# A change to a kernel

A Trainium2 kernel in raw Bass. Each change is traced through the code before it is run; then its result is given, and at the end why.

## The inputs

From the reference program:

~~~python
D_MODEL = 1024
BATCH = 1
SEQ = 256
DEPTH = 2
CHUNK = 64
Q_BLOCK = 128
N_A_LAYERS = DEPTH // 2
N_B_LAYERS = DEPTH - N_A_LAYERS
EPS = 1e-6
NEG = -1e30
A_HEADS = 16
A_HEAD_DIM = D_MODEL // A_HEADS
IDX_HEADS = 8
IDX_DIM = 64
TOPK_MAX = 256
A_IN_COLS = A_HEADS * A_HEAD_DIM + 2 * A_HEAD_DIM + IDX_HEADS * IDX_DIM + IDX_DIM + IDX_HEADS
N_BUCKETS = 32
MAX_DISTANCE = 128
B_HEADS = 16
QK_NOPE = 64
QK_ROPE = 32
QK_DIM = QK_NOPE + QK_ROPE
V_DIM = 64
KV_LORA = 256
Q_LORA = 384
ROPE_THETA = 10000.0
D_FF = 4 * D_MODEL
DEPTH_2 = 1
MLSTM_HEADS = 4
MLSTM_HEAD_DIM = D_MODEL // MLSTM_HEADS
MLSTM_WIDTH = MLSTM_HEADS * MLSTM_HEAD_DIM
MLSTM_CONV = 4
MLSTM_CHUNK = 128
ATTN_GROUPS = ((128, 1), (512, 4), (2048, 16))
ATTN_HEADS_PER_GROUP = 8
ATTN_HEAD_DIM = 64
ATTN_N_GROUPS = len(ATTN_GROUPS)
ATTN_HEADS = ATTN_N_GROUPS * ATTN_HEADS_PER_GROUP
ATTN_WIDTH = ATTN_HEADS * ATTN_HEAD_DIM
ATTN_OUT = ATTN_HEADS_PER_GROUP * ATTN_HEAD_DIM
ATTN_BLOCK = 128
def setup_inputs(seed=0):
    out = dict(first_inputs(seed))
    for name, value in second_inputs(seed + 1).items():
        if name != "x":
            out[name + "_2"] = value
    return out
def setup_inputs(seed=0):
    import zlib
    import numpy as np
    out = dict(_drawn_inputs(seed))
    spreads = {}
    factors = {'a_q_norm': 8.0,
     'a_k_norm': 8.0,
     'kv_norm': 8.0,
     'kv_lora_norm': 8.0,
     'k_norm': 8.0,
     'b_attn_norm': 8.0,
     'b_q_lora_norm': 8.0,
     'b_q_norm': 8.0,
     'norm_mix_g_2': 8.0,
     'conv_b_2': 200.0,
     'mlstm_norm_g_2': 47.006,
     'norm_ffn_g_2': 6.544,
     'rel_bias_2': 2.9,
     'norm_final_g_2': 20.171}
    for name, (base, spread) in spreads.items():
        noise = np.random.default_rng([zlib.crc32(name.encode()), seed]).standard_normal(out[name].shape)
        drawn = base * np.exp(spread * noise) if base else spread * noise
        out[name] = __import__('jax').numpy.asarray(drawn.astype(out[name].dtype))
    for name, factor in factors.items():
        out[name] = (out[name] * factor).astype(out[name].dtype)
    return out
~~~

## The kernel

This version passes the check below. Parts that the changes do not touch are left out, as marked.

~~~python
from contextlib import ExitStack
import math
import numpy as np
import concourse.bass as bass
from concourse import mybir
F32 = mybir.dt.float32
F32R = mybir.dt.float32r
BF16 = mybir.dt.bfloat16
ALU = mybir.AluOpType
ACT = mybir.ActivationFunctionType
AX = mybir.AxisListType.X
P = 128
SEQ = 256
NB = SEQ // P
D = 1024
KT = D // P
CHUNK = 64
EPS = 1e-6
# ... lines 19 to 24 left out
B_HEADS, NOPE, ROPE, V_DIM = 16, 64, 32, 64
QK_DIM = NOPE + ROPE
# ... lines 27 to 38 left out
V_LKV, V_LQ, V_ML, V_AQ, V_AK, V_BK, V_BQ, V_CB = 56, 58, 61, 69, 70, 71, 72, 73
# ... lines 40 to 81 left out
def program(nc, t):
# ... lines 83 to 87 left out
    with ctx:
# ... lines 89 to 110 left out
        st = sb("st", [P, 496])
# ... lines 112 to 115 left out
        with nc.sbuf_tensor("arena", [P, 20480], F32) as arena:
            pass
        down_split = sb("down_split", [P, 4 * 3584], F32R)
        psum = ctx.enter_context(nc.psum_tensor("psum", [P, 8, 512], F32))
# ... lines 120 to 123 left out
        def area(at, *dims, rows=P):
            n = int(np.prod(dims))
            v = arena[0:rows, at:at + n]
            if len(dims) == 2:
                v = v.rearrange("p (a b) -> p a b", b=dims[1])
            if len(dims) == 3:
                v = v.rearrange("p (a b c) -> p a b c", b=dims[1], c=dims[2])
            return v
# ... lines 132 to 134 left out
        done = {}
        def plan(name, events):
            s = sem(name)
            for n, e in enumerate(events):
                assert e not in done, e
                done[e] = (s, n + 1)
            return s
        chunks = []
        def add(name, loads, n, lo="pool", down=None):
# ... lines 144 to 282 left out
        full_sem = [sem(f"bank{b}_full") for b in range(8)]
        read_sem = [sem(f"bank{b}_read") for b in range(8)]
        uses = [0] * 8
        full, read, bank = {}, {}, {}
# ... lines 287 to 332 left out
        plan("a_input_scale_ready", ["A.rs"])
        plan("index_keys_doubled", ["A.kid"])
        plan("indexer_relu_ready", [f"A.relu{h}" for h in range(IDX_HEADS)])
        plan("a_mean_ready", ["A.k.ms", "A.q.ms0", "A.q.ms1"])
        plan("a_root_ready", ["A.k.sd", "A.q.sd0", "A.q.sd1"])
        plan("a_query_factor_ready", ["A.q.rs0", "A.q.rs1"])
# ... lines 339 to 348 left out
        plan("latent_low_ready", ["B.z0.lo", "B.z1.lo", "B.z2.lo"])
        plan("key_latent_copied", ["B.ckv0", "B.ckv1"])
# ... lines 351 to 365 stand in the diff
        plan("a_query_squares", [f"A.q.sq{j}{b}" for j in range(2) for b in range(NB)])
        plan("conv_ready", [f"C.conv{2 * j}" for j in range(8)])
# ... lines 368 to 415 left out
        A = {"q": area(0, NB, 1024), "sq": area(2048, NB, 1024), "qT": area(4096, KT, SEQ),
             "qiT": area(6144, 4, SEQ), "kiT": area(7168, SEQ), "kvw": area(7424, NB, 200),
             "kid": area(7824, NB, 128), "kdup": area(8080, NB, 128), "kT": area(8336, SEQ),
             "score": area(8592, NB, SEQ), "P": area(9104, 4, 384), "PT": area(10640, 2, 384),
             "o": area(12304, 4, 512), "toep": area(14352, 16, SEQ)}
        vrows = area(14352, 2, P)
        lrow_a, lrow_c = area(14608, 512, rows=16), area(19472, 512, rows=24)
        one_hot_a, one_hot_c = area(15632, 512, rows=32), area(18448, 512, rows=32)
        off_c = area(18960, 512, rows=24)
        casts = area(19984, 2, P)
        relb = area(20240, 64, rows=32)
        half_buf, sum_buf, sqr_buf = area(4096, 2, 512), area(5120, 512), area(5632, 512)
# ... lines 428 to 434 stand in the diff
             "hm": area(14344, NB, 1024),
             "acc": area(14344, 2, SEQ), "toep": area(16392, 2, GROUPS * SEQ),
             "gT": area(16392, 2, SEQ, rows=M_HEADS), "g": area(16904, 4, SEQ, rows=M_HEADS),
             "E": area(17928, 2, 384), "ST": area(19080, 2, 384),
             "va": area(6144, NB, 1536), "gate": area(10240, 16, SEQ), "P": area(17928, 2, 1152),
             "PT0": area(14344, 2, 768), "PT1": area(9216, 2, 384), "rd": area(15880, SEQ), "y": area(16136, SEQ),
             "junk": area(18696, SEQ),
             "pa": area(0, KT, SEQ), "m": area(2048, 2, 2 * SEQ)}
        neg_row = area(16904 + 2 * SEQ, SEQ + P, rows=M_HEADS)
        ones4 = area(18184, SEQ, rows=M_HEADS)
        down_hi = [down_split[:, 7168 * j:7168 * j + 3584] for j in range(2)]
        down_lo = [down_split[:, 7168 * j + 3584:7168 * j + 7168] for j in range(2)]
        wsum = area(14336, 4, 512)
        raw_bufs = [raw[0][:, :], raw[1][:, :], down_raw[:, 0:SLOT], area(16384, SLOT),
                    landing[:, 0:SLOT], landing[:, SLOT:2 * SLOT], down_raw[:, 0:SLOT],
                    area(11008, SLOT), area(13056, SLOT), area(15104, 1152)]
# ... lines 451 to 454 left out
        gate_buf, rs_row = area(18432, 512), area(18944, SEQ)
        fin_g = area(19456, D)
        scaled_part = raw[0][:, 0:1536].rearrange("p (a n) -> p a n", n=512)
        fin = area(10240, NB, D)
# ... lines 459 to 461 left out
        ss4, sd, rs, ms = st[:, 314:318], st[:, 2:4], st[:, 4:6], st[:, 0:2]
        spare = st[:, 320:321]
        hs, hd, hr = st[:, 8:40], st[:, 40:72], st[:, 72:104]
        mx, nmx, den, rden = st[:, 104:112], st[:, 112:120], st[:, 120:152], st[:, 152:184]
        gain_a, far = st[:, 184:192], st[:, 192:193]
        acol, ecol = st[:, 216:224], st[:, 224:232]
        mden, mrec, msum, mmu, mvar = (st[:, 232:240], st[:, 240:248], st[:, 248:256],
                                       st[:, 256:264], st[:, 264:272])
        mrstd = st[:, 272:280]
# ... lines 471 to 477 stand in the diff
        rs2 = st[:, 308:310]
        late_bank = {"M0": (7, 6, 0, 1), "M1": (7, 6, 0, 1), "F": (7, 5, 0, 1), "B": (7, 6, 5, 4), "C": (7, 6, 5, 4)}
# ... lines 480 to 485 left out
        def up2(ap, n):
            return ap.unsqueeze(2).to_broadcast([ap.shape[0], ap.shape[1], n])
        tab_loads = [(relb[:, 0:16], t["rel_bias"]), (one_hot_a, t["c_one_a"])]
        const_loads = [(relb[:, 16:40], t["rel_bias_2"]), (one_hot_c, t["c_one_c"]), (off_c, t["c_off_c"]),
                       (casts[:, 0, :], t["c_chunk_mask"]), (casts[:, 1, :], t["c_later"]),
                       (pick_row[:, :], t["c_pick"]), (rope[:, :, :], t["c_rope"]),
                       (ropeg[:, :], t["k_norm"][NOPE:QK_DIM].partition_broadcast(P)), (turn_tab[:, :], t["c_turn"]),
# ... lines 493 to 513 left out
        def _(pe):
            def open_bank(name, b):
# ... lines 516 to 518 left out
                bank[name], full[name], read[name] = b, (full_sem[b], uses[b]), (read_sem[b], uses[b])
# ... lines 520 to 522 left out
            def weights(c):
                pe.wait_ge(lo_sem[chunks[c]["lo"]], low[c])
# ... lines 525 to 696 left out
            def mlp(i):
# ... lines 698 to 702 left out
                def up_step(c, s_count, lo_count, j2, tiles=None):
                    pe.wait_ge(lo_sem[chunks[c]["lo"]], lo_count)
# ... lines 705 to 713 left out
                def down_step(c, h_count, lo_count, j3, start, last):
                    pe.wait_ge(lo_sem[chunks[c]["lo"]], lo_count)
# ... lines 716 to 747 left out
            def attention(L, logits, vcol, tag, between):
# ... lines 749 to 753 left out
                def outputs(h):
# ... lines 755 to 757 left out
                    wait_read(f"{L}.h{h}.T")
# ... lines 759 to 827 left out
            low_ready = norm_tile("A")
# ... lines 829 to 998 left out
            def queries_b(j, banks, between=None):
                c = index[f"uq{j}"]
                hi, lo = slot(c, 3, 384)
                weights(c)
                for blk, b in enumerate(banks):
                    out = open_bank(f"uq{j}.{blk}", b)
                    for k in range(3):
                        ins = three(out[:, 0:384], cqT[:, 0, k, blk * P:blk * P + P], cqT[:, 1, k, blk * P:blk * P + P],
                                    hi[:, k, :], lo[:, k, :], k == 0, k == 2)
                    close_bank(ins, f"uq{j}.{blk}")
                    if between and blk == 0:
                        between()
                chunk_done[c] = full[f"uq{j}.1"]
# ... lines 1012 to 1032 left out
            def keys_turned(us, banks):
                pe.wait_ge(*read[f"ukv{us[0] // 4}.3"])
                pe.wait_ge(*done[f"B.kr{us[0] // 4}"])
                for u, b in zip(us, banks):
                    heads_turned("k", u, b)
            def queries_turned(us, banks):
                for u, b in zip(us, banks):
                    wait_read(f"uq{u // 2}.1")
                    heads_turned("q", u, b)
            for nt in range(3):
                pe.wait_ge(*done[f"B.z{nt}.lo"])
            queries_b(0, (4, 5), latent_turned)
# ... lines 1045 to 1047 left out
            for blk in range(NB):
                for nt in range(3):
                    ins = nc.tensor.matmul(out[:, blk:blk + 1], B["zsq"][:, nt, blk * P:blk * P + P], ones_sq[:, 0:1],
# ... lines 1051 to 1053 left out
                wait_read(f"B.cT{k}")
            keys_values(0, (3, 6, 7, 2))
            keys_values(1, (0, 1, 4, 5))
# ... lines 1057 to 1066 stand in the diff
                    wait_read(f"B.kT{h // 2}")
                out = open_bank(f"B.h{h}.S", logit_bank[h % 4])
                for blk, c0, w in ((0, 0, 128), (1, 128, 256)):
                    nc.tensor.matmul(out[:, c0:c0 + w], B["qT"][:, h, blk * P:blk * P + P],
                                     B["kT"][:, h, 0:w], start=True, stop=False, skip_group_check=True)
                    ins = nc.tensor.matmul(out[:, c0 + w - P:c0 + w], ident_bf[:, :], chunk_mask[:, :],
                                           start=False, stop=True, skip_group_check=True)
# ... lines 1074 to 1093 stand in the diff
                late_transposes("C", "M1", half)
            def token_part(name, part, banks, ready=None):
                if part == 0:
# ... lines 1097 to 1218 left out
            def outputs_c(i):
                pair = (2 * i, 2 * i + 1)
                out = open_bank(f"C.y{i}", 0)
                for h in pair:
                    for s in range(3):
                        wait_read(f"C.h{h}.T{s}")
# ... lines 1225 to 1275 left out
            def wide_step(name, b, lo_count, free, tiles=None):
                c = index[f"ffn.{name}"]
                pe.wait_ge(lo_sem[chunks[c]["lo"]], lo_count)
# ... lines 1279 to 1322 left out
        def _(sp):
# ... lines 1324 to 1329 left out
            def freed(cs, r=None):
                users = [prev_raw[c] for c in cs]
                if chunks[users[0]]["down"]:
                    semaphore, values = down_low_raw, [whole_count(*chunks[x]["down"]) for x in users]
                else:
                    semaphore, values = lo_sem[chunks[users[0]]["lo"]], [low[x] for x in users]
# ... lines 1336 to 1421 left out
        def _(pool):
# ... lines 1423 to 1426 left out
            def run(ins, then=None):
                if then is None:
                    n_pool[0] += 1
                    then = (pool_step, n_pool[0])
                ins.then_inc(then[0], 1)
                pool.wait_ge(*then)
            T = nc.gpsimd.tensor_tensor
            def turn_tables():
                pool.wait_ge(s_const, 16 * N_CONST)
                for half in range(2):
                    g = ropeg[:, 16 * half:16 * half + 16].unsqueeze(1).to_broadcast([P, 8, 16])
                    v = rope[:, :, 64 * half:64 * half + 64].rearrange("p a (b d) -> p a b d", d=16)
                    for blk in range(NB):
                        run(T(v[:, blk, :, :], v[:, blk, :, :], g[:, 0:4, :], ALU.mult))
            def rotate_key():
                for blk in range(NB):
                    pool.wait_ge(*done[f"B.ckv{blk}"])
                for blk in range(NB):
                    parts = []
                    for half, name in ((0, "Ra"), (1, "Rb")):
# ... lines 1447 to 1467 stand in the diff
                    q = A["q"][:, blk, 512 * j:512 * j + 512].rearrange("p (h d) -> p h d", d=A_DIM)
                    run(nc.gpsimd.tensor_tensor(q, q, up2(hr[:, blk * 16 + 8 * j:blk * 16 + 8 * j + 8], A_DIM), ALU.mult),
                        done[f"A.qn{j}"] if blk else None)
            for c in range(NC):
                if chunks[c]["name"] in ("wo0", "wo1"):
                    scale_queries(int(chunks[c]["name"][2]))
                if chunks[c]["name"] == "dqb":
                    turn_tables()
                if chunks[c]["name"] == "ukv1":
# ... lines 1477 to 1487 stand in the diff
                n = chunks[c]["n"]
                pool.wait_ge(hi_sem, high[c])
                step = n // 4 if chunks[c]["name"][0:2] in ("dk", "uq", "uk", "bo") else n
                for at in range(0, n, step):
                    ins = T(wlo[split_of[c]][:, at:at + step], raw_bufs[raw_of[c]][:, at:at + step],
                            f(whi[split_of[c]][:, at:at + step]), ALU.subtract)
                ins.then_inc(lo_sem["pool"], 1)
            def add_part(j, b, half, op):
# ... lines 1496 to 1499 left out
                run(T(h, h, scaled_part[:, j, :], op), done[f"Z.p{b}{half}"])
# ... lines 1501 to 1510 left out
        def _(act):
            n_act = [0]
            def run(out, in_, func, then=None, **kw):
                ins = nc.scalar.activation(out, in_, func, **kw)
                if then is None:
                    n_act[0] += 1
                    then = (act_step, n_act[0])
                ins.then_inc(then[0], 1)
                act.wait_ge(*then)
            next_split = [0]
            def split_one(c, landed_value, done_pair):
# ... lines 1522 to 1525 left out
                nc.scalar.activation(whi[split_of[c]][:, 0:n], raw_bufs[raw_of[c]][:, 0:n], ACT.Copy).then_inc(hi_sem, 1)
            def split_static(c):
                split_one(c, landed[c], None if prev_split[c] is None else chunk_done[prev_split[c]])
            def down_high(s, p, loop=None, parts=("raw", "sum")):
# ... lines 1530 to 1532 left out
                if p == down_steps[s] - 1:
                    act.wait_ge(raw_sem[raw_of[c]], landed[c])
                    act.wait_ge(seven_done, sums_count(s, p - 2))
                    nc.scalar.activation(down_hi[p % 2][:, 0:SLOT], raw_bufs[raw_of[c]], ACT.Copy).then_inc(down_high_raw, 1)
                    return
                if "raw" in parts:
# ... lines 1539 to 1541 left out
                    nc.scalar.activation(down_hi[p % 2][:, 0:1536], raw_bufs[raw_of[c]][:, 512:SLOT],
                                         ACT.Copy).then_inc(down_high_raw, 1)
                if "sum" in parts:
                    act.wait_ge(down_sum, count(lambda x: 3 * sums_count(s, x)))
                    nc.scalar.activation(down_hi[p % 2][:, 1536:3584], wsum.rearrange("p a n -> p (a n)"),
                                         ACT.Copy).then_inc(down_high_sum, 1)
            def hidden_copy(s, p, loop=None):
# ... lines 1549 to 1555 left out
                nc.scalar.activation(hidden_hi[p % 2][:, v], hidden[:, v], ACT.Copy).then_inc(hidden_high, 1)
            def first_copy(n):
                act.wait_ge(*full[f"{n}.M1"])
                run(scaled_part[:, 0, :], psum[:, 4, :], ACT.Copy, done["Z.ws0"], scale=late_scale[:, 1:2])
                nc.scalar.activation(wsum[:, 0, :], psum[:, 4, :], ACT.Copy).then_inc(read[f"{n}.M1"][0], 1)
            def split_to(name_or_index):
                last = index[name_or_index] if isinstance(name_or_index, str) else name_or_index
                while next_split[0] <= min(last, NC - 1):
                    c = next_split[0]
                    if not chunks[c]["down"]:
                        split_static(c)
                    next_split[0] += 1
# ... lines 1568 to 1579 left out
            def final_norm():
                for b in range(NB):
# ... lines 1582 to 1585 left out
                    act.wait_ge(*done[f"Z.ms{b}"])
                    run(sd[:, b:b + 1], ss4[:, 2 * b + 1:2 * b + 2], ACT.Sqrt, done[f"Z.sd{b}"],
                        bias=ms[:, b:b + 1], scale=1.0 / D)
                act.wait_ge(*done["Z.rs1"])
# ... lines 1590 to 1592 left out
            def late_norm(n, tag, behind_high=None):
                for k in range(KT):
# ... lines 1595 to 1599 left out
                    nc.scalar.activation(xA[:, 0, k, :], psum[:, late_bank[n][2 * (k // 4) + k % 2], at:at + 256],
                                         ACT.Copy, scale=vec(gain_of[n][0] + k)).then_inc(done[f"{n}.hi{k}"][0], 1)
# ... lines 1602 to 1610 left out
            def mlp(i):
# ... lines 1612 to 1615 left out
                def step(u_count, sq_count, j2, j3, splits):
                    act.wait_ge(up_full, u_count)
                    nc.scalar.activation(half_buf[:, j2, :].rearrange("p (a b) -> p a b", b=SEQ),
                                         psum[:, 4 + 2 * j2:6 + 2 * j2, SEQ:512], ACT.Copy).then_inc(half_done, 1)
# ... lines 1620 to 1622 left out
                    nc.scalar.activation(xC[:, 1024 * j3:1024 * j3 + 512], sqr_buf, ACT.Copy).then_inc(hhi_done, 1)
# ... lines 1624 to 1654 left out
            for k in range(KT):
# ... lines 1656 to 1659 left out
                nc.scalar.activation(xA[:, 0, k, :], psum[:, k % 4, (k // 4) * 256:(k // 4) * 256 + 256], ACT.Copy,
                                     scale=gain_a[:, k:k + 1]).then_inc(done[f"A.hi{k}"][0], 1)
# ... lines 1662 to 1665 left out
            nc.scalar.activation(whi[0][:, 800:1600], raw[0][:, 800:1600], ACT.Copy).then_inc(hi_sem, 1)
# ... lines 1667 to 1669 left out
            nc.scalar.activation(whi[split_of[c]][:, 1024:SLOT], raw_bufs[raw_of[c]][:, 1024:SLOT], ACT.Copy).then_inc(hi_sem, 1)
# ... lines 1671 to 1677 left out
            act.wait_ge(*done["A.ms"])
# ... lines 1679 to 1691 left out
            act.wait_ge(*done["A.k.ms"])
# ... lines 1693 to 1710 left out
            def query_root(j):
                act.wait_ge(*done[f"A.q.ms{j}"])
# ... lines 1713 to 1717 left out
            act.wait_ge(*done["A.rs"])
# ... lines 1719 to 1731 left out
            def heads(L, tag, between, behind=0):
                split_at = {"A": {6: 1, 10: 2}, "B": {5: 0, 8: 1, 11: 2}}[L]
                for h in range(16):
# ... lines 1735 to 1738 left out
                    for blk, c0, w in ((0, 0, 128), (1, 128, 256)):
# ... lines 1740 to 1744 left out
                        else:
                            run(B["P"][:, h % 4, c0:c0 + w], psum[:, bank[f"B.h{h}.S"], c0:c0 + w], ACT.Exp,
                                read[f"B.h{h}.S"] if blk else None, bias=nmx[:, c:c + 1],
                                scale=hr[:, blk * 16 + h:blk * 16 + h + 1], accum_out=den[:, at:at + 1])
# ... lines 1749 to 1768 left out
            for g, (x, v) in enumerate(((xB, V_B), (xA, V_KV))):
                for k in range(KT):
# ... lines 1771 to 1777 left out
                    nc.scalar.activation(x[:, 0, k, :], psum[:, late_bank["B"][2 * (k // 4) + k % 2], at:at + 256],
                                         ACT.Copy, scale=vec(v + k)).then_inc(done[f"B.{'qk'[g]}hi{k}"][0], 1)
                    if g and k == 3:
                        split_to("dkvb")
            ckvT = xC[:, 0:1024].rearrange("p (s k n) -> p s k n", s=2, k=2)
            cqT = xC[:, 1024:2560].rearrange("p (s k n) -> p s k n", s=2, k=3)
            def latent_high(nt):
                act.wait_ge(*full[f"B.z{nt}"])
                run(cqT[:, 0, nt, :], psum[:, bank[f"B.z{nt}"], 0:SEQ], ACT.Copy, done[f"B.z{nt}.hi"], scale=vec(V_LQ + nt))
            def latent_square(nt):
                act.wait_ge(*done[f"B.z{nt}.lo"])
                run(B["zsq"][:, nt, :], psum[:, bank[f"B.z{nt}"], 0:SEQ], ACT.Square, read[f"B.z{nt}"])
            def input_square(b):
                for i in (2 * b, 2 * b + 1):
                    run(b_junk, hres[:, b, (i % 2) * 512:(i % 2) * 512 + 512],
                        ACT.Square, done[f"B.ss{b}"] if i % 2 else None, accum_out=ss4[:, i:i + 1])
            def copy_queries(j, blk):
# ... lines 1795 to 1802 stand in the diff
                name, blk = f"ukv{g}.{i}", i // 2
                act.wait_ge(*full[name])
                src = psum[:, bank[name], :].rearrange("p (h d) -> p h d", d=P)
                run(B["v"][:, blk, 512 * g + 256 * (i % 2):512 * g + 256 * (i % 2) + 256].rearrange("p (h d) -> p h d", d=V_DIM),
                    src[:, :, NOPE:P], ACT.Copy, scale=cks[:, blk:blk + 1])
# ... lines 1808 to 1816 stand in the diff
                    scale=vec(V_BK))
            for nt in range(3):
                latent_high(nt)
            split_to("uq0")
            for nt in range(3):
                latent_square(nt)
            split_to("ukv0")
            input_square(0)
            for blk in range(NB):
                act.wait_ge(*full[f"B.dkv{blk}"])
                run(B["ckv"][:, blk, :], psum[:, bank[f"B.dkv{blk}"], 0:288], ACT.Copy, done[f"B.ckv{blk}"])
            input_square(1)
            for k in range(2):
                act.wait_ge(*full[f"B.cT{k}"])
                run(ckvT[:, 0, k, :], psum[:, bank[f"B.cT{k}"], 0:SEQ], ACT.Copy, done[f"B.cT{k}.hi"], scale=vec(V_LKV + k))
            split_to("ukv1")
            act.wait_ge(*done["B.ckd"])
            run(ckroot, ckd, ACT.Sqrt, done["B.ckroot"])
            copy_queries(0, 0)
            copy_queries(0, 1)
            split_to("uq1")
            act.wait_ge(*done["B.cks"])
            for i in range(4):
                keys_values(0, i)
            split_to("uq2")
# ... lines 1842 to 1870 stand in the diff
            run(spare, ident[:, 0:1], ACT.Sqrt)
            late_norm("C", "M1")
            for b in range(NB):
                act.wait_ge(*done[f"C.ms{b}"])
                run(sd[:, b:b + 1], ms[:, b:b + 1], ACT.Sqrt, done[f"C.sd{b}"])
            split_to("vm1a")
            act.wait_ge(*full["C.rs"])
            run(row_scale, psum[:, bank["C.rs"], 0:SEQ], ACT.Copy, read["C.rs"])
# ... lines 1879 to 1920 left out
            def mlstm_tail(h):
# ... lines 1922 to 1927 left out
                for blk in range(NB):
                    run(C["junk"], C["hm"][:, blk, h * 256:h * 256 + 256],
                        ACT.Square, done["C.var"] if h == M_HEADS - 1 and blk else None,
                        bias=mmu[:, blk * 4 + h:blk * 4 + h + 1], accum_out=mvar[:, blk * 4 + h:blk * 4 + h + 1])
# ... lines 1932 to 2009 left out
            for b in range(NB):
                act.wait_ge(*done[f"F.ms{b}"])
                run(sd[:, b:b + 1], ms[:, b:b + 1], ACT.Sqrt, done[f"F.sd{b}"])
            split_to(c0 + 3)
            act.wait_ge(*full["F.rs"])
# ... lines 2015 to 2057 left out
        def _(dve):
            n_dve = [0]
            V = nc.vector
            def run(ins, then=None):
                if then is None:
                    n_dve[0] += 1
                    then = (dve_step, n_dve[0])
                ins.then_inc(then[0], 1)
                dve.wait_ge(*then)
# ... lines 2067 to 2145 left out
            def late_norm(n, tag, behind_low=None):
# ... lines 2147 to 2163 left out
                for b in range(NB):
                    if n != "F":
                        mean_square(n, b)
                    if n in ("C", "F"):
                        dve.wait_ge(*done[f"{n}.sd{b}"])
# ... lines 2169 to 2173 left out
            def final_norm():
# ... lines 2175 to 2178 left out
                def factor(b):
                    dve.wait_ge(*done[f"Z.sd{b}"])
# ... lines 2181 to 2261 left out
            dve.wait_ge(*done["A.sd"])
# ... lines 2263 to 2278 left out
            dve.wait_ge(*done["A.k.sd"])
# ... lines 2280 to 2305 left out
            def query_factor(j):
                dve.wait_ge(*done[f"A.q.sd{j}"])
# ... lines 2308 to 2321 left out
            def turned(L, h):
                S = A if L == "A" else B
                dve.wait_ge(*full[f"{L}.h{h}.T"])
                run(V.tensor_copy(S["PT"][:, h % 2, :], bk(f"{L}.h{h}.T", 0, 384)), read[f"{L}.h{h}.T"])
            def normed_out(L, g):
                S = A if L == "A" else B
                dve.wait_ge(*full[f"{L}.o{g}"])
                run(V.reciprocal(rden[:, g * 8:g * 8 + 8], den[:, g * 8:g * 8 + 8]))
                ins = V.tensor_tensor(S["o"][:, g, :].rearrange("p (h d) -> p h d", d=64),
                                      bk(f"{L}.o{g}", 0, 512).rearrange("p (h d) -> p h d", d=64),
                                      up2(rden[:, g * 8:g * 8 + 8], 64), ALU.mult)
# ... lines 2333 to 2337 left out
            def heads(L, row_min, between):
                for h in range(16):
                    if L == "B" and h == 0:
                        turned(L, 0)
                    if h < 13:
# ... lines 2343 to 2349 stand in the diff
                        normed_out(L, (h - 5) // 4)
                    if h == 12 or (h == 8 and L == "B"):
                        out_low(L, (h - 8) // 4)
# ... lines 2353 to 2358 left out
            def min_a(h):
                dve.wait_ge(*full[f"A.h{h}.S"])
                for blk, c0, w in ((0, 0, 128), (1, 128, 256)):
                    at = (h % 4) * 2 + blk
                    run(V.tensor_tensor_reduce(out=A["P"][:, h % 4, c0:c0 + w], in0=bk(f"A.h{h}.S", c0, c0 + w),
                                               in1=A["toep"][:, h, 256 - w:256], scale=1.0, scalar=3e38,
# ... lines 2365 to 2391 left out
                    V.scalar_tensor_tensor(x[:, 1, k, :], psum[:, late_bank["B"][b], at:at + 256], vec(v + k),
                                           f(x[:, 0, k, :]), ALU.mult, ALU.subtract).then_inc(
                        (done[f"B.{'qk'[g]}lo{k}"] if g == 0 or k % 4 < 2 else read[f"B.xT{b}"])[0], 1)
# ... lines 2395 to 2411 left out
                    run(V.tensor_tensor_reduce(out=B["lsq"][:, c0:c1], in0=src, in1=B["ckv"][:, blk, c0:c1], scale=1.0, scalar=0.0, op0=ALU.mult,
                                               op1=ALU.add, accum_out=sums[:, blk:blk + 1]),
                        read[f"B.dkv{blk}"] if c0 else None)
# ... lines 2415 to 2420 left out
            run(V.tensor_scalar(ms, ms, 1.0 / D, EPS, ALU.mult, ALU.add))
            run(V.reciprocal(rmean, ms))
            run(V.tensor_scalar(qbase, ms, EPS * QK_DIM * EPS, None, ALU.mult))
            run(V.tensor_scalar(ckd[:, 0:2], ms, EPS, None, ALU.mult))
# ... lines 2425 to 2427 left out
            run(V.scalar_tensor_tensor(qbase, bk("B.zz", 0, 2), EPS * QK_DIM / Q_LORA, qbase, ALU.mult, ALU.add), read["B.zz"])
            dve.wait_ge(*done["B.ckroot"])
# ... lines 2430 to 2448 stand in the diff
            def key_sums(g):
                for blk in range(NB):
# ... lines 2451 to 2467 stand in the diff
                    run(V.tensor_tensor(B["k"][:, blk, h0:h0 + 512].rearrange("p (h d) -> p h d", d=P)[:, :, 0:NOPE],
                                        bk(name, 0, 512).rearrange("p (h d) -> p h d", d=P)[:, :, 0:NOPE],
                                        up2(khr[:, c:c + 4], NOPE), ALU.mult), read[name])
            def queries_turned(u):
                dve.wait_ge(*full[f"B.qT{u}"])
                run(V.tensor_tensor(B["qT"][:, 2 * u:2 * u + 2, :], bk(f"B.qT{u}", 0, 512).rearrange("p (a b) -> p a b", b=SEQ),
                                    turn_tab[:, :].unsqueeze(1).to_broadcast([P, 2, SEQ]), ALU.mult), read[f"B.qT{u}"])
            def max_b(h):
                dve.wait_ge(*full[f"B.h{h}.S"])
                for blk, c0, w in ((0, 0, 128), (1, 128, 256)):
                    run(V.tensor_reduce(bk(f"B.h{h}.S", 384 + blk, 385 + blk), bk(f"B.h{h}.S", c0, c0 + w), AX, ALU.max))
                at = (h % 4) * 2
# ... lines 2480 to 2503 stand in the diff
            mlp(1, "bo")
            late_norm("C", "M1")
            run(V.memset(C["vm"][:, :, 256:257], 1.0), done["C.ones"])
            run(V.memset(ones4, 1.0))
            rows2 = row_scale.unsqueeze(1).to_broadcast([P, 2, SEQ])
# ... lines 2509 to 2541 left out
            dve.wait_ge(*read["C.rs"])
# ... lines 2543 to 2708 left out
            dve.wait_ge(*read["F.rs"])
# ... lines 2710 to 2713 left out
            def gate_scale(p, loop=None):
                dve.wait_ge(gu_full, count(lambda x: 2 * x + 1, p, loop))
                V.tensor_tensor(gate_buf.rearrange("p (a b) -> p a b", b=SEQ),
                                psum[:, (4, 5)[p] if p < 2 else 0, :].rearrange("p (a b) -> p a b", b=SEQ),
                                rs_row.unsqueeze(1).to_broadcast([P, 2, SEQ]), ALU.mult).then_inc(gate_scaled, 1)
# ... lines 2719 to 2786 left out
~~~

## The check

Each version is built for the chip and then run in the instruction-level simulator with its race detector on. The run must end, and the outputs must be finite and agree with the reference within bounds. A version can fail by a data race, a semaphore race, a deadlock, NaN or inf, wrong values, a read of memory that it has not written, or a refusal by the build. The simulator fills memory that was never written with NaN and refuses most reads of bytes that still belong to an earlier tile.

## Change 1, to the kernel above

~~~diff
--- before.py
+++ after.py
@@ -351,15 +351,14 @@
         plan("key_latent_summed", ["B.ckd"])
         plan("key_latent_root", ["B.ckroot"])
         plan("key_latent_scale", ["B.cks"])
-        plan("query_squares", [f"B.qsq{j}{b}" for j in range(3) for b in range(NB)])
-        plan("last_query_squares", [f"B.qsq3{b}" for b in range(NB)])
+        plan("query_squares", [f"B.qsq{j}{b}" for j in range(2) for b in range(NB)])
+        plan("last_query_squares", [f"B.qsq{j}{b}" for j in (2, 3) for b in range(NB)])
         plan("query_squares_summed", [f"B.qsum{j}{b}" for j in range(4) for b in range(NB)])
-        plan("query_sums_ready", ["B.q.ms"])
         plan("query_root_ready", ["B.q.sd"])
         plan("key_squares", [f"B.ksq{g}{i}" for g in range(2) for i in range(4)])
-        plan("key_sums_ready", ["B.k.ms0", "B.k.ms1"])
+        plan("key_squares_summed", [f"B.ksum{g}{b}" for g in range(2) for b in range(NB)])
         plan("key_root_ready", ["B.k.sd0", "B.k.sd1"])
-        plan("key_rope_factor", ["B.kfr0", "B.kfr1"])
+        plan("key_factor_ready", ["B.k.rs0", "B.k.rs1"])
         plan("key_rope_scaled", ["B.kr0", "B.kr1"])
         plan("key_rope_turned", ["B.R"])
         plan("turn_table_ready", ["B.turn"])
@@ -428,7 +427,7 @@
         B = {"k": area(0, NB, 2048), "q": area(4096, NB, 2048), "v": area(8192, NB, 1024),
              "kT": area(10240, 16, SEQ), "qT": area(14336, 16, SEQ), "ckv": area(18432, NB, 288),
              "R": area(19008, NB, 2 * ROPE), "Ra": area(19136, NB, 2 * ROPE), "Rb": area(19264, NB, 2 * ROPE),
-             "lsq": area(19392, 288), "zsq": area(10240, 3, SEQ), "ksq": area(16384, 2 * NB, 512), "qsq": area(19680, NB, 384), "lastsq": area(17408, NB, 384), "midsq": area(16384, NB, 384),
+             "lsq": area(19392, 288), "zsq": area(10240, 3, SEQ), "ksq": area(16384, 2 * NB, 512), "qsq": area(19680, NB, 384), "lastsq": area(17408, NB, 384), "midsq": area(16384, NB, 384), "nextsq": area(15104, NB, 384),
              "P": area(4096, 4, 384), "PT": area(6144, 2, 384), "o": area(0, 4, 512)}
         C = {"qa": area(0, 12, SEQ), "ka": area(3072, 12, SEQ), "qk": area(6144, 16, SEQ),
              "vm": area(10240, NB * M_HEADS, 257), "so": area(12296, NB, 1024),
@@ -471,7 +470,7 @@
         krs = st[:, 280:282]
         late_scale = st[:, 282:284]
         top8 = st[:, 288:296]
-        khs, khd, khr, kfr = st[:, 352:384], st[:, 384:416], st[:, 416:448], st[:, 448:480]
+        khs, khd, khr = st[:, 352:384], st[:, 384:416], st[:, 416:448]
         ckd, ckroot, cks = st[:, 480:484], st[:, 484:488], st[:, 488:490]
         rmean, kbase, qbase, csum = st[:, 490:492], st[:, 492:494], st[:, 494:496], st[:, 310:312]
         mx3 = st[:, 304:308]
@@ -1057,10 +1056,9 @@
             queries_b(1, (3, 6))
             keys_turned((0, 1), (7, 2))
             queries_b(2, (3, 6))
+            queries_b(3, (7, 2))
             keys_turned((2, 3), (0, 1))
-            queries_turned((0, 1), (4, 5))
-            queries_b(3, (7, 2))
-            queries_turned((2, 3), (3, 6))
+            queries_turned((0, 1, 2, 3), (4, 5, 3, 6))
             def logits_b(h):
                 if h % 2 == 0:
                     wait_read(f"B.qT{h // 2}")
@@ -1074,20 +1072,20 @@
                 close_bank(ins, f"B.h{h}.S")
             def between_b(i, part):
                 if (i, part) == (0, 2):
-                    keys_turned((7,), (1,))
+                    queries_turned((5,), (1,))
                 if (i, part) == (1, 2):
                     queries_turned((6,), (1,))
                 if (i, part) == (3, 1):
                     queries_turned((7,), (0,))
             pe.wait_ge(*done["cast"])
+            keys_turned((4, 5), (0, 1))
             logits_b(0)
-            keys_turned((4,), (0,))
+            keys_turned((6,), (7,))
             logits_b(1)
-            keys_turned((5, 6), (1, 7))
             logits_b(2)
             queries_turned((4,), (0,))
             logits_b(3)
-            queries_turned((5,), (1,))
+            keys_turned((7,), (1,))
             attention("B", logits_b, lambda s, h: B["v"][:, s, h * 64:h * 64 + 64], "bo", between_b)
             mlp(1)
             for half in range(2):
@@ -1447,21 +1445,22 @@
                         x = B["ckv"][:, blk, 256 + 16 * half:272 + 16 * half].unsqueeze(1).to_broadcast([P, 4, 16])
                         v = rope[:, blk, 64 * half:64 * half + 64].rearrange("p (b d) -> p b d", d=16)
                         run(T(B[name][:, blk, :].rearrange("p (b d) -> p b d", d=16), v, x, ALU.mult))
-                run(T(B["R"], B["Ra"], B["Rb"], ALU.add), done["B.R"])
+                run(T(B["R"], B["Ra"], B["Rb"], ALU.add))
+            def scale_rotated():
+                pool.wait_ge(*done["B.ckroot"])
+                run(T(B["R"], B["R"], up2(ckroot[:, 2:4], 2 * ROPE), ALU.mult), done["B.R"])
             def scale_key_rope(g):
-                pool.wait_ge(*done[f"B.kfr{g}"])
+                pool.wait_ge(*done[f"B.k.rs{g}"])
                 for blk in range(NB):
                     k = B["k"][:, blk, 1024 * g:1024 * g + 1024].rearrange("p (h d) -> p h d", d=P)[:, :, NOPE:P]
                     c = 16 * g + 8 * blk
-                    run(T(k, B["R"][:, blk:blk + 1, :].to_broadcast([P, 8, 64]), up2(kfr[:, c:c + 8], 64), ALU.mult),
+                    run(T(k, B["R"][:, blk:blk + 1, :].to_broadcast([P, 8, 64]), up2(khr[:, c:c + 8], 64), ALU.mult),
                         done[f"B.kr{g}"] if blk else None)
             def square_queries(j):
                 for blk in range(NB):
                     pool.wait_ge(*read[f"uq{j}.{blk}"])
-                    if j == 1:
-                        pool.wait_ge(*done[f"B.qsum0{blk}"])
                     q = B["q"][:, blk, 512 * j:512 * j + 512].rearrange("p (h d) -> p h d", d=P)[:, :, 0:QK_DIM]
-                    run(T(B["midsq" if j == 2 else "qsq"][:, blk, :].rearrange("p (h d) -> p h d", d=QK_DIM), q, q, ALU.mult), done[f"B.qsq{j}{blk}"])
+                    run(T(B["nextsq" if j else "qsq"][:, blk, :].rearrange("p (h d) -> p h d", d=QK_DIM), q, q, ALU.mult), done[f"B.qsq{j}{blk}"])
             def scale_queries(j):
                 pool.wait_ge(*done[f"A.q.rs{j}"])
                 for blk in range(NB):
@@ -1477,11 +1476,12 @@
                     rotate_key()
                 if chunks[c]["name"] == "uq1":
                     square_queries(0)
+                if chunks[c]["name"] == "uq2":
+                    scale_rotated()
                 if chunks[c]["name"] == "uq3":
                     scale_key_rope(0)
                 if chunks[c]["name"] == "bo0":
                     square_queries(1)
-                    square_queries(2)
                     scale_key_rope(1)
                 if chunks[c]["down"] or chunks[c]["lo"] != "pool":
                     continue
@@ -1795,8 +1795,9 @@
                 act.wait_ge(*full[f"uq{j}.{blk}"])
                 src = psum[:, bank[f"uq{j}.{blk}"], 0:384].rearrange("p (h d) -> p h d", d=QK_DIM)
                 q = B["q"][:, blk, 512 * j:512 * j + 512].rearrange("p (h d) -> p h d", d=P)
-                if j == 3:
-                    run(B["lastsq"][:, blk, :], psum[:, bank[f"uq{j}.{blk}"], 0:384], ACT.Square, done[f"B.qsq3{blk}"])
+                if j >= 2:
+                    run(B["midsq" if j == 2 else "lastsq"][:, blk, :], psum[:, bank[f"uq{j}.{blk}"], 0:384], ACT.Square,
+                        done[f"B.qsq{j}{blk}"])
                 run(q[:, :, 0:QK_DIM], src, ACT.Copy)
                 run(q[:, :, QK_DIM:P], src[:, :, NOPE:QK_DIM], ACT.Copy, read[f"uq{j}.{blk}"])
             def keys_values(g, i):
@@ -1808,9 +1809,11 @@
                 run(B["ksq"][:, 2 * g + blk, 256 * (i % 2):256 * (i % 2) + 256].rearrange("p (h d) -> p h d", d=NOPE),
                     src[:, :, 0:NOPE], ACT.Square, done[f"B.ksq{g}{i}"])
             def key_root(g):
-                act.wait_ge(*done[f"B.k.ms{g}"])
-                v = khd[:, 16 * g:16 * g + 16]
-                run(v, v, ACT.Sqrt, done[f"B.k.sd{g}"])
+                for blk in range(NB):
+                    act.wait_ge(*done[f"B.ksum{g}{blk}"])
+                    c = 16 * g + 8 * blk
+                    run(khd[:, c:c + 8], khs[:, c:c + 8], ACT.Sqrt, done[f"B.k.sd{g}"] if blk else None,
+                        bias=kbase[:, blk:blk + 1], scale=1.0 / QK_DIM)
             def keys_turned(u):
                 act.wait_ge(*full[f"B.kT{u}"])
                 run(B["kT"][:, 2 * u:2 * u + 2, :], bank_view(f"B.kT{u}", B["kT"][:, 0:2, :]), ACT.Copy, read[f"B.kT{u}"],
@@ -1842,29 +1845,34 @@
             key_root(0)
             for i in range(4):
                 keys_values(1, i)
+            split_to("uq3")
             copy_queries(1, 0)
             copy_queries(1, 1)
             key_root(1)
-            split_to("uq3")
             keys_turned(0)
             keys_turned(1)
-            copy_queries(2, 0)
-            copy_queries(2, 1)
-            keys_turned(2)
-            keys_turned(3)
-            copy_queries(3, 0)
-            copy_queries(3, 1)
-            keys_turned(4)
-            keys_turned(5)
-            act.wait_ge(*done["B.q.ms"])
-            run(hd, hd, ACT.Sqrt, done["B.q.sd"])
+            for j in (2, 3):
+                for blk in range(NB):
+                    copy_queries(j, blk)
+            for u in (2, 3):
+                keys_turned(u)
+            for blk in range(NB):
+                act.wait_ge(*done[f"B.qsum3{blk}"])
+                c = blk * 16
+                run(hd[:, c:c + 16], hs[:, c:c + 16], ACT.Sqrt, done["B.q.sd"] if blk else None, bias=qbase[:, blk:blk + 1])
             run(spare, ident[:, 0:1], ACT.Exp)
-            keys_turned(6)
+            for u in (4, 5, 6):
+                keys_turned(u)
+            def turned_b(h):
+                act.wait_ge(*full[f"B.h{h}.T"])
+                run(B["PT"][:, h % 2, :], psum[:, bank[f"B.h{h}.T"], 0:384], ACT.Copy, read[f"B.h{h}.T"])
             def between_b(h):
+                if h == 2:
+                    keys_turned(7)
                 if h == 3:
                     act.wait_ge(*full["B.qT5"])
-                if h == 4:
-                    keys_turned(7)
+                if h in (3, 12):
+                    turned_b(h - 2)
             heads("B", "bo", between_b, 2)
             mlp(1)
             split_to(index["vm0a"] + 1)
@@ -2343,7 +2351,7 @@
                         row_min(h + 3)
                     if L == "A" and h == 8:
                         out_low(L, 0)
-                    if L == "A" or h:
+                    if L == "A" or h not in (0, 1, 10):
                         turned(L, h)
                     between(h)
                     if h in (5, 9, 13):
@@ -2430,19 +2438,14 @@
             run(V.reciprocal(cks, ckroot[:, 0:2]), done["B.cks"])
             low_of("ukv1")
             run(V.tensor_tensor(kbase, krs, rmean, ALU.mult))
-            run(V.tensor_scalar(kbase, kbase, QK_DIM * EPS, None, ALU.add))
+            run(V.tensor_scalar(kbase, kbase, 1.0 / QK_DIM, EPS, ALU.mult, ALU.add))
             run(V.tensor_tensor(kbase, kbase, ckd[:, 0:2], ALU.mult))
             def query_sums(j):
                 for blk in range(NB):
                     dve.wait_ge(*done[f"B.qsq{j}{blk}"])
                     c = blk * 16 + 4 * j
-                    run(V.tensor_reduce(hs[:, c:c + 4], B[("qsq", "qsq", "midsq", "lastsq")[j]][:, blk, :].rearrange("p (h d) -> p h d", d=QK_DIM),
+                    run(V.tensor_reduce(hs[:, c:c + 4], B[("qsq", "nextsq", "midsq", "lastsq")[j]][:, blk, :].rearrange("p (h d) -> p h d", d=QK_DIM),
                                         AX, ALU.add), done[f"B.qsum{j}{blk}"])
-            def query_means():
-                for blk in range(NB):
-                    c = blk * 16
-                    run(V.tensor_scalar(hd[:, c:c + 16], hs[:, c:c + 16], qbase[:, blk:blk + 1], None, ALU.add),
-                        done["B.q.ms"] if blk else None)
             def query_factors():
                 dve.wait_ge(*done["B.q.sd"])
                 run(V.reciprocal(hr, hd))
@@ -2451,17 +2454,11 @@
                     dve.wait_ge(*done[f"B.ksq{g}{2 * blk + 1}"])
                     c = 16 * g + 8 * blk
                     run(V.tensor_reduce(khs[:, c:c + 8], B["ksq"][:, 2 * g + blk, :].rearrange("p (h d) -> p h d", d=NOPE),
-                                        AX, ALU.add))
-                    run(V.tensor_scalar(khd[:, c:c + 8], khs[:, c:c + 8], kbase[:, blk:blk + 1], 1.0 / QK_DIM,
-                                        ALU.add, ALU.mult), done[f"B.k.ms{g}"] if blk else None)
+                                        AX, ALU.add), done[f"B.ksum{g}{blk}"])
             def key_scale(g):
                 dve.wait_ge(*done[f"B.k.sd{g}"])
                 v = slice(16 * g, 16 * g + 16)
-                run(V.reciprocal(khr[:, v], khd[:, v]))
-                for blk in range(NB):
-                    c = 16 * g + 8 * blk
-                    run(V.tensor_scalar(kfr[:, c:c + 8], khr[:, c:c + 8], ckroot[:, 2 + blk:3 + blk], None, ALU.mult),
-                        done[f"B.kfr{g}"] if blk else None)
+                run(V.reciprocal(khr[:, v], khd[:, v]), done[f"B.k.rs{g}"])
                 for i in range(4):
                     name, blk, c = f"ukv{g}.{i}", i // 2, 16 * g + 8 * (i // 2) + 4 * (i % 2)
                     h0 = 1024 * g + 512 * (i % 2)
@@ -2480,24 +2477,22 @@
                 run(V.scalar_tensor_tensor(nmx[:, at:at + 2], bk(f"B.h{h}.S", 384, 386), -1.0, hr[:, h:h + 17:16], ALU.mult, ALU.mult),
                     done[f"B.h{h}.max"])
             def between_b(h):
-                if h in (0, 3, 6):
+                if h in (1, 3, 6):
                     queries_turned(5 + h // 3)
             key_sums(0)
             key_scale(0)
             key_sums(1)
             key_scale(1)
-            query_sums(0)
+            for j in range(3):
+                query_sums(j)
+            query_sums(3)
             queries_turned(0)
             queries_turned(1)
-            query_sums(1)
-            query_sums(2)
+            query_factors()
             queries_turned(2)
-            query_sums(3)
-            query_means()
+            max_b(0)
             queries_turned(3)
-            query_factors()
-            for h in range(2):
-                max_b(h)
+            max_b(1)
             queries_turned(4)
             max_b(2)
             heads("B", max_b, between_b)
~~~

### Trace

**1. The hunks in order.**
- Plans: `qsq2*` moves from `query_squares` to `last_query_squares`; `B.q.ms`, `B.k.ms*` and `B.kfr*` go; `B.ksum{g}{b}` and `B.k.rs{g}` arrive.
- `nextsq` at `area(15104, 2, 384)`; `kfr` removed from `st`.
- PE: `queries_b(3)` earlier, qT0..3 in one call on banks 4, 5, 3, 6; kT4..7 and qT5 change places around the logits.
- Pool: `scale_rotated` added, `khr` replaces `kfr`, `square_queries(2)` and a `qsum0` wait removed.
- ACT: squares for j = 2 and 3; key and query roots take a bias; `split_to("uq3")` earlier; `turned_b` takes heads 1 and 10; kT7 at h = 2.
- DVE: means removed, `kbase` rescaled, start order changed, `turned` skips 1 and 10, qT5 at h = 1.

**2. Event counts.** `query_squares` expects qsq00, 01, 10, 11 as 1..4. Pool makes j = 0 at `uq1` and j = 1 at `bo0`, each blk 0 then 1. `last_query_squares` expects 20, 21, 30, 31; ACT's `for j in (2, 3): for blk` gives that order. `key_squares_summed` gets 1, 2 from `key_sums(0)` and 3, 4 from `key_sums(1)`. `query_squares_summed` still reaches 8 in j order. Each counter has one incrementing engine, and no printed wait for the removed events remains.

**3. Arithmetic.** The old key radicand was (khs + (krs·rmean + 96·EPS)·ckd)/96. The new one is khs/96 + (krs·rmean/96 + EPS)·ckd, which is equal. The query root is sqrt(hs + qbase), as before. Key rope was R·(khr·ckroot[2+blk]); it is now (R·ckroot[2+blk])·khr. `up2(ckroot[:, 2:4], 64)` is [P, 2, 64], matching R. All Pool operands are SBUF. A [P, 1] pointer bias on ACT is legal.

**4. Are those operands written in time?** `kbase` and `qbase` come from DVE `run` calls that complete before `key_sums(0)`, and ACT waits on `B.ksum` or `B.qsum3`. The qsum30 value is 7, which on DVE follows j = 0, 1, 2 of both blocks, so hs[0:16] is complete; value 8 covers hs[16:32]. Pool waits for `B.ckroot`, and `khr` is covered by `B.k.rs{g}`.

**5. Does `nextsq` hit live data?** It spans 15104..15872. qT starts at 14336 with 256 per head, so this is heads 3..5, written by `queries_turned(1)` and `(2)`. DVE runs `query_sums(1)`, with its completion wait, before both. The same span starts raw buffer `area(15104, 1152)`, whose size is one uq chunk (3·384). Is a weight still unread there? Pool writes `nextsq` at `bo0`, after its own `uq3` subtraction, itself behind `pool.wait_ge(hi_sem, high[c])`; so the DMA landed and ACT's read finished. If the slot held uq1, Pool's own earlier read is known complete by the `read["uq1.{blk}"]` wait in `square_queries(1)`, because PE's uq1 products waited for Pool's low part. The buffer map (`raw_of`) is left out, but `bo0` itself in that slot would already have met qT writes.

**6. `midsq` and `lastsq` against `ksq`.** `midsq` 16384..17152 covers ksq 0 and part of 1; `lastsq` 17408..18176 covers ksq 2 and part of 3. ACT writes them only after `key_root(1)`, whose `ksum10` and `ksum11` waits (3, 4) follow every key sum on DVE. `queries_turned(4)` and later overwrite these bytes after `query_sums(2)` and `(3)` on the same engine. Dropping the qsum0 wait is safe because j = 1 no longer uses `qsq`.

**7. Can the earlier `split_to("uq3")` hang?** It needs the previous user of its split slot. Were that uq2, uq2.1 would need banks 3 and 6 read by `copy_queries(1)`, now later: a cycle. With a single slot, however, the old `split_to("uq2")` would have waited for uq1, whose banks need `key_scale(0)` and hence the later `key_root(0)`; that version would have hung. So with slots rotating the previous user is uq1 or older. uq1.1 needs Pool's `uq1` low part and DVE's `key_scale(0)`, both free by then. The allocation lines are left out.

**8. PE banks before the logits.**
- uq2 on 3, 6 waits for copy 1; uq3 on 7, 2 waits for ACT's kT0, kT1, which precede copy 2.
- kT2, 3 on 0, 1 and qT0, 1 on 4, 5 wait for `key_scale(1)`; qT2, 3 on 3, 6 wait for copy 2.
- kT4, 5 on 0, 1 wait for ACT's kT2, 3, and for `B.kr1`, made at `bo0` after `square_queries(1)`.
- kT6 on 7 waits for copy 3; qT4 on 0 for kT4; kT7 on 1 for kT5.

DVE reaches `queries_turned(0)` only after `query_sums(3)`, and PE issues uq3 before qT0, so no cycle forms.

**9. `max_b(0)` before `queries_turned(3)`.** If `logit_bank[0]` were 6, logits 0 would wait for qT3's read, which DVE does after `max_b(0)`. `logit_bank` is left out. Banks 3, 4 and 5 are released by qT2, 0 and 1 first, and bank 2 by copy 3. No printed line shows the hanging value; this stays a residual risk.

**10. P over q.** P slots cover blk 0 heads 0–2, 3–5, 6–8, 9–11. Exp 0 waits for max 0, after qT2 was read; exp 1 follows qT3; exp 2 follows `queries_turned(4)` then `max_b(2)`. Exp 3 needs qT5, and the h = 3 wait on `full["B.qT5"]` is kept; the left-out loop fixes its place before the exponent.

**11. The attention handover.** qT5 at PE (0,2) reuses bank 1 after kT7, which ACT reads at h = 2, before it waits for qT5 at h = 3. qT6 then waits for DVE's h = 1 read, behind max 4, so logits 4 must precede PE (1,2); the attention body is left out. ACT's wait for `h1.T` at h = 3 follows exp 1, and for `h10.T` at h = 12 follows exp 10. `turned_b` uses the same PT slot parity, full event and read event as DVE; DVE skips exactly {1, 10}. `outputs(h)` uses `wait_read`, so the change of engine is ordered through PE. Bank read counts stay sequential because each reopening waits for the preceding read.

**12. k and o.** `o[0]` overwrites k blk 0 from DVE h = 5; kT7 is now transposed before attention, earlier than before. `khr` is written once per group and then only read.

**13. Weighing.** No certain fault appears. The riskiest new access is Pool's `nextsq` write over the raw buffer and future qT; Pool's `hi_sem` wait for `uq3`, its `read["uq1.{blk}"]` waits and DVE's `query_sums(1)` before `queries_turned(1)` close it. Left-out bank tables and the attention body leave some chance of deadlock. The forecast is a pass.

Verdict before the run: it passes the check (chance of passing: 77 in 100).

### Result

The version passed the check. It also gave the right result on a Trainium2 chip.

## Why change 1 passed

A near version failed with a data race:

~~~text
RaceCondition: Single-core race (core 0)
WRITE(arena) without proper synchronization with prior op WRITE(arena) which is Pool instruction #72, but this WRITE is only synchronized with Pool instructions through #67.
Prior Instruction I-7112 :  PL TensorTensor wait:S[bank3_read]>=12 out=[dt.float32@arena_set+15104:[[20480, 128], [1, 384]]] in=[dt.float32@arena_set+4608:[[20480, 128], [128, 4], [1, 96]], dt.float32@arena_set+4608:[[20480, 128], [128, 4], [1, 96]]] op=AluOpType.mult  update:S[query_squares]++1
[cut]
~~~

From that version to this one (the hunks that bear on the fault; 7 others are left out):

~~~diff
--- before.py
+++ after.py
@@ -2443,5 +2445,5 @@
                     dve.wait_ge(*done[f"B.qsq{j}{blk}"])
                     c = blk * 16 + 4 * j
-                    run(V.tensor_reduce(hs[:, c:c + 4], B[("qsq", "qsq", "midsq", "lastsq")[j]][:, blk, :].rearrange("p (h d) -> p h d", d=QK_DIM),
+                    run(V.tensor_reduce(hs[:, c:c + 4], B[("qsq", "nextsq", "midsq", "lastsq")[j]][:, blk, :].rearrange("p (h d) -> p h d", d=QK_DIM),
                                         AX, ALU.add), done[f"B.qsum{j}{blk}"])
             def query_factors():
@@ -2482,15 +2484,14 @@
             key_sums(1)
             key_scale(1)
-            query_sums(0)
+            for j in range(3):
+                query_sums(j)
+            query_sums(3)
             queries_turned(0)
             queries_turned(1)
-            query_sums(1)
-            query_sums(2)
+            query_factors()
             queries_turned(2)
-            query_sums(3)
+            max_b(0)
             queries_turned(3)
-            query_factors()
-            for h in range(2):
-                max_b(h)
+            max_b(1)
             queries_turned(4)
             max_b(2)
~~~

The riskiest place is the scratch `"nextsq": area(15104, NB, 384)`, columns 15104 to 15872. `qT` starts at 14336 with 256 columns a head, so the scratch lies on heads 3 to 5. `queries_turned(1)` writes heads 2 and 3, columns 14848 to 15360, from DVE, and `queries_turned(2)` writes heads 4 and 5; the squares in the scratch are written by Pool.

What keeps this right is `for j in range(3): query_sums(j)` placed before `queries_turned(0)`. `query_sums(1)` waits on `B.qsq10` and `B.qsq11`, then reads the scratch and waits for its own completion, so both Pool writes and the read precede any `qT` write.

In the near version DVE ran `queries_turned(0)` and `queries_turned(1)` before `query_sums(1)`. Its message names Pool I-7112, output 15104 with 384 columns, input 4608 (which is 4096 + 512, so j = 1, block 0) and semaphore `query_squares`. The later write is not identified; it is likely the DVE write of `queries_turned(1)`, ordered with Pool only through #67, not #72. The rule that overlapping writes need synchronization comes from the message; the overlap comes from the code.

The near `query_sums(1)` also read `"qsq"` although Pool wrote j = 1 into `nextsq`. That would sum the wrong squares; its effect on the output was not run. The new tuple reads `"nextsq"`.

The trace in hindsight. Step 5 decided it: the overlap with heads 3 to 5 and `query_sums(1)` standing before `queries_turned(1)` are what the near run's race turns on. 

Steps 5, 7, 9 and 11 partly rested on left-out lines: `raw_of`, the split slots, `logit_bank` and the attention body. The pass settles the deadlock doubts of 7, 9 and 11 for this build, and the raw-buffer doubt of 5 in the simulator; the chip run gave the right result too.

To carry over. When scratch is laid over a buffer that another engine fills later, check that the filling engine has already waited for the scratch's writer and finished its reads before its first overlapping write, and that the reader names the same scratch as the writer.
